# A change to a kernel

A Trainium2 kernel in raw Bass. Each change is traced through the code before it is run; then its result is given, and at the end why.

## The inputs

From the reference program:

~~~python
D_MODEL = 1024
BATCH = 1
SEQ = 256
DEPTH = 2
GRID_W = 64
CTX_LEN = 256
N_BRANCH = 3
BRANCH_W = 1024
Q_BLOCK = 128
EPS = 1e-6
ROPE_BASE = 10000.0
NEG_INF = -1e30
MLA_HEADS = 8
MLA_NOPE = 64
MLA_ROPE = 32
MLA_V = 128
MLA_Q_RANK = 384
MLA_KV_RANK = 256
DIFF_HEADS = 8
DIFF_HD = 64
DIFF_V = 2 * DIFF_HD
SWA_HEADS = 16
SWA_KV_HEADS = 4
SWA_GROUP = SWA_HEADS // SWA_KV_HEADS
SWA_HD = 64
WINDOW = 128
IN_SPLITS = (MLA_Q_RANK, MLA_KV_RANK, MLA_ROPE,
             DIFF_HEADS * 2 * DIFF_HD, DIFF_HEADS * 2 * DIFF_HD, DIFF_HEADS * DIFF_V,
             SWA_HEADS * SWA_HD, SWA_KV_HEADS * SWA_HD, SWA_KV_HEADS * SWA_HD,
             N_BRANCH * BRANCH_W, N_BRANCH * D_MODEL)
D_IN = sum(IN_SPLITS)
DEPTH_2 = 4
N_MIXERS = 3
CHUNK = 128
A_WIDTH = 2 * D_MODEL
A_GROUPS = 8
A_GROUP_DIM = A_WIDTH // A_GROUPS
HEAD_DIM = 128
B_HEADS = D_MODEL // HEAD_DIM
B_PATTERNS = ((128, 1), (512, 4), (2048, 16))
N_B_GROUPS = len(B_PATTERNS)
B_WIDTH = B_HEADS * HEAD_DIM
def setup_inputs(seed=0):
    out = dict(first_inputs(seed))
    for name, value in second_inputs(seed + 1).items():
        if name != "x":
            out[name + "_2"] = value
    return out
def setup_inputs(seed=0):
    import zlib
    import numpy as np
    out = dict(_drawn_inputs(seed))
    spreads = {}
    factors = {'b_mod': 3.304,
     'norm_g': 3.666,
     'mla_q_norm': 8.0,
     'mla_kv_norm': 8.0,
     'diff_subln': 6.383,
     'swa_sink': 8.0,
     'b_q_gain_2': 5.345,
     'b_k_gain_2': 6.35}
    for name, (base, spread) in spreads.items():
        noise = np.random.default_rng([zlib.crc32(name.encode()), seed]).standard_normal(out[name].shape)
        drawn = base * np.exp(spread * noise) if base else spread * noise
        out[name] = __import__('jax').numpy.asarray(drawn.astype(out[name].dtype))
    for name, factor in factors.items():
        out[name] = (out[name] * factor).astype(out[name].dtype)
    return out
~~~

## The kernel

This version passes the check below. Parts that the changes do not touch are left out, as marked.

~~~python
import math
from contextlib import ExitStack
import concourse.bass as bass
import numpy as np
from concourse import mybir
F32 = mybir.dt.float32
F32R = mybir.dt.float32r
ALU = mybir.AluOpType
ACT = mybir.ActivationFunctionType
AX_X = mybir.AxisListType.X
P = 128
D = 1024
KD = D // P
CTX_TILES = (0, 1)
LAT_TILES = (2, 3)
ALL_TILES = CTX_TILES + LAT_TILES
# ... lines 17 to 23 left out
OFF_SQ, OFF_SKV, OFF_Z, OFF_GM = 3744, 4768, 5280, 8352
# ... lines 25 to 29 left out
PART_SLOTS = 4
KT = 2
LAG = 3
PV_LAG = LAG + 2
# ... lines 34 to 39 stand in the diff
                     ("gain2", 32), ("final_norm", 8)):
    VEC[_name] = _at
    _at += _rows
# ... lines 43 to 48 stand in the diff
        self.sems, self.count, self.seen = {}, {}, {}
    def sem(self, name):
        if name not in self.sems:
            self.sems[name] = self.ctx.enter_context(self.nc.semaphore(name))
        return self.sems[name]
    def up(self, name, key=None):
        self.count[name] = self.count.get(name, 0) + 1
        self.seen[name, key] = (name, self.count[name])
        return self.sem(name), 1
    def same(self, name, key, other):
        self.seen[name, key] = (other, self.count[other])
    def emptying(self, name, key, job):
        self.seen[name, key] = ("emptied", job)
    def at(self, name, key=None):
        if not self.known:
            return self.sem(name), 1
        other, value = self.known[name, key]
        if other == "emptied":
            return self.emptied(value)
        return self.sem(other), value
# ... lines 69 to 74 left out
    def filled(self, key):
        b, n = self.bank(key)
        return self.sem(f"bank{b}_filled"), n
# ... lines 78 to 80 left out
    def empties(self, key):
        return self.sem(f"bank{self.bank(key)[0]}_emptied"), 1
class Unit:
    def __init__(self, kind, key, tiles, left, src, rows, col, width, **more):
        self.kind, self.key, self.tiles, self.left, self.width = kind, key, tiles, left, width
        kt = rows // P
        self.chunks = [(src, k, min(KT, kt - k), col, width) for k in range(0, kt, KT)]
# ... lines 88 to 118 stand in the diff
        steps[n] = ("gemm", steps[n][1], before)
    owed = []
    def modulation_due():
        while owed:
            steps.append(("modulation",) + owed.pop(0))
    def mod(l, j):
        place(modulation_unit(l, j))
# ... lines 126 to 128 left out
    for l in (0, 1):
        qt = ALL_TILES if l == 0 else LAT_TILES
        w_in = ("w_in", l)
# ... lines 132 to 155 left out
        for j in range(2):
            pend.append(gemm("mla_q", ("uq", l, j), qt, ("c", l), ("mla_w_uq", l), QR, 384 * j, 384, j=j))
            with_turn(pend.pop(0))
        steps.append(("attend_first", l, 0, qt))
        if l == 0:
            steps.append(("small",))
# ... lines 162 to 188 stand in the diff
        for name, col, tiles in (("dq", OFF_DQ, qt), ("dk", OFF_DK, ALL_TILES)):
            for j in range(2):
                pend.append(gemm("rope", (name, l, j), tiles, ("h", l), w_in, D, col + 512 * j, 512, j=j, name=name))
                if len(pend) > 1:
                    with_turn(pend.pop(0))
# ... lines 194 to 293 left out
C_PART = {"q": ("qc", slice(0, QR), 0), "kv": ("kvc", slice(QR, QR + KVR), 4)}
# ... lines 295 to 307 left out
def program(nc, dram, out, known):
    ctx = ExitStack()
    with ctx:
        S = Signals(nc, ctx, known)
        steps, chunks, to_split = plan()
        units = [s[1] for s in steps if s[0] == "gemm"]
        top = [(nc.sbuf_base + 63) // 64 * 64]
        def place(name, shape, dt=F32, at=None):
            size = 4 * int(np.prod(shape[1:]))
            where = top[0] if at is None else at
            if at is None:
                top[0] += (size + 31) // 32 * 32
            return nc.alloc_sbuf_tensor_at(name, shape, dt, offset=where)
        X_AT = top[0]
# ... lines 322 to 325 left out
        RAW = place("w_raw", [P, RAW_SLOTS, KT, 512])
        WH_AT = top[0]
        WH = place("w_high_part", [P, PART_SLOTS, KT, 512], F32R)
        WL = place("w_low_part", [P, PART_SLOTS, KT, 512], F32R)
        MORE = place("w_raw_more", [P, 2 * PART_SLOTS, KT, 512], at=WH_AT)
# ... lines 331 to 336 stand in the diff
        top[0] += 5 * K16
        QT = place("q_turned", [P, 8, 512], at=R)
        KTT = place("k_turned", [P, 8, 512], at=R + K16)
        QH = place("q_high", [P, 8, 512], F32R, at=R)
        KH = place("k_high", [P, 8, 512], F32R, at=R + K16)
        QL_ACC = place("q_low_by_acc", [P, 8, 512], F32R, at=R + 4 * K16)
# ... lines 343 to 352 left out
        YH = place("y_high", [P, KD, 512], F32R, at=R)
        YL = place("y_low", [P, KD, 512], F32R, at=R + K16)
        MC = place("mla_c", [P, 4, QR + KVR + ROT], at=R + 3 * K16 + 20480)
        CH = place("c_high", [P, 5, 512], F32R, at=R + 3 * K16)
        CL = place("c_low", [P, 5, 512], F32R, at=R + 3 * K16 + 10240)
        XN = place("x_normed", [P, 4, D], at=R + 3 * K16)
        G = place("g", [P, 4, D], at=R + 2 * K16)
        GATE = place("gate", [P, 2, D], at=H_AT)
        GATE_LAT = place("gate_lat", [P, KD, 512], at=H_AT)
        AH = place("acc_high", [P, KD, 512], F32R, at=H_AT + K16)
        AL = place("acc_low", [P, KD, 512], F32R, at=R + 3 * K16)
        JUNK4 = place("update_junk", [P, 4, D], at=R)
        JUNK = place("squares_junk", [P, 2, D], at=R)
        U = place("a_u", [P, 2, 2048], at=R)
        VV = place("a_v", [P, 2, 2048], at=R + K16)
        WIDEH = place("wide_high", [P, 16, 256], F32R, at=R + 2 * K16)
        WIDEL = place("wide_low", [P, 16, 256], F32R, at=R + 3 * K16)
        GAIN = place("a_gain_row", [P, 2048], at=R + 4 * K16)
        WS = place("a_ws", [P, 8, P], at=R + 4 * K16 + 8192)
        WST = place("a_ws_turned", [P, 8, P], at=R + 4 * K16 + 12288)
        QTB = place("b_q_turned", [P, NBG, BH, 256], at=R)
        KTB = place("b_k_turned", [P, NBG, BH, 256], at=R + 24576)
# ... lines 375 to 379 left out
        XC = place("c_x", [P, 2, 2048], at=R)
        YC = place("c_y", [P, 2, 2048], at=R + K16)
        MT = place("c_pool_matrix", [P, 4, 384], at=R + 4 * K16)
        IDENT = place("ident", [P, P])
        ONES = place("ones", [P, P])
# ... lines 385 to 388 left out
        VCOL = place("vec_cols", [P, NVEC])
        VCOL2 = place("vec2_cols", [P, NVEC2])
        CCOL = place("cond_cols", [P, 2 * KD])
        COND = place("cond", [P, KD, 2])
        SIGC = place("cond_sigmoid", [P, KD, 2])
        UNUSED = place("table_results", [P, 32])
        MODV = place("mod_cols", [P, 2, 24, 2])
        HA = place("h_scale", [P, 2, KD, 2])
# ... lines 397 to 403 left out
        NM = place("neg_max", [P, 8, 2])
        LS = place("row_sums", [P, 2, 2, 16])
        ES = place("sink_exp", [P, 2, 16])
        RL = place("row_inverse", [P, 2, 2, 16])
# ... lines 408 to 410 left out
        STAT = place("stats", [P, 3, 32])
        BST = place("b_stats", [P, 4, 3, 4])
        ROWS = place("vec_rows", [P, 3, P], at=R + 4 * K16)
        TRIL = SMASK[:, 0, :]
        assert top[0] <= nc.sbuf_usable_end, (top[0], nc.sbuf_usable_end)
        banks = [ctx.enter_context(nc.psum_tensor(f"bank{b}", [P, 512], F32)) for b in range(8)]
        POOL = {"wide": (0, 1, 2, 3), "turn": (4, 5), "out": (6, 7), "turn4": (4, 5, 6, 7)}
        def stage(n):
            return STG[:, 512 * (n % 4):512 * (n % 4) + 512]
        def probs_at(r, i):
            return stage(i) if r == 1 else STG[:, 512 * ((i + 4) % 6):512 * ((i + 4) % 6) + 512]
        def spare(n):
            return STG[:, 2048 + 512 * (n % 2):2560 + 512 * (n % 2)]
        def ps(key):
            return banks[S.bank(key)[0]]
# ... lines 426 to 435 left out
        staged = [(s[1], t) for s in steps if s[0] == "gemm" and s[1].kind in
                  ("mla_q", "mla_kv", "rope", "swa_k", "b_qk") for t in s[1].tiles]
        stage_no = {(u.key, t): n for n, (u, t) in enumerate(staged)}
        busy = [step for step in steps if step[0] not in ("modulation", "small")]
        before_norm = {before[1].key for before, step in zip(busy, busy[1:]) if before[0] == "gemm" and
                       step[0] in ("norm", "mla_norm")}
# ... lines 442 to 447 stand in the diff
                return RAW[:, c], (S.sem(f"w_landed{c}"), 16)
            if c < extra:
                return MORE[:, c - RAW_SLOTS], (S.sem(f"more_landed{c - RAW_SLOTS}"), 16)
            n = (c - extra) % RAW_SLOTS
            return RAW[:, n], (S.sem(f"w_landed{n}"), 16 * ((c - extra) // RAW_SLOTS + 2))
# ... lines 453 to 506 left out
        def items(l, r, qt):
            return [(t, h) for t in qt for h in range(HEADS[r])]
        def by_vector(u, n):
            return u.kind in ("b_qk", "mla_kv") or (n % 2 == 1 and u.kind == "mla_q")
        def parted(u, t):
            l, cols = u.key[1], slice(P * t, P * t + P)
# ... lines 513 to 528 left out
        def _(sp):
            def rows(name, src, at, count, which):
                sp.dma_start(ROWS[at:at + count, which, :], src).then_inc(S.sem("cond_landed"), 16)
# ... lines 532 to 538 stand in the diff
            rows("c_ctx", dram["c_ctx"].rearrange("(k p) -> k p", p=P), 0, KD, 2)
            rows("c", dram["c"].rearrange("a (k p) -> (a k) p", p=P), KD, KD, 2)
            sp.dma_start(IDENT[:, :], dram["k_ident"]).then_inc(S.sem("ident_landed"), 16)
            for c in range(RAW_SLOTS):
                weights(c)
            for t in ALL_TILES:
                x = dram["ctx"] if t in CTX_TILES else dram["x"]
                sp.dma_start(X[:, t, :], x[0, P * (t % 2):P * (t % 2) + P, :]).then_inc(S.sem(f"x{t}_landed"), 16)
            for c in range(RAW_SLOTS, len(chunks)):
                weights(c)
            for t in LAT_TILES:
                for j in range(2):
                    sp.wait_ge(*S.at("x_updated", (5, t, j)))
                sp.dma_start(out[0, P * (t - 2):P * (t - 2) + P, :], X[:, t, :]).then_inc(S.sem("stored"), 16)
            sp.wait_ge(S.sem("stored"), 32)
        @block.gpsimd
        def _(pool):
            nc.gpsimd.memset(ONES[:, :], 1.0).then_inc(*S.up("ones"))
# ... lines 557 to 559 left out
                load(ROWS[at:at + count, which, :], src, "rows_landed")
            def load_window(l, qt):
                for t in qt:
# ... lines 563 to 568 stand in the diff
            rows("kv_norm", dram["mla_kv_norm"].rearrange("l (k p) -> (l k) p", p=P), VEC["kv_norm"], 4, 0)
            rows("subln", dram["diff_subln"], VEC["subln"], 2, 0)
            rows("gain2", dram["norm_gain_2"].rearrange("l (k p) -> (l k) p", p=P), VEC["gain2"], 32, 0)
# ... lines 572 to 576 left out
            pool.wait_ge(*S.at("w_low", to_split[1]))
            for n in range(2):
                load(CSH[:, n, :, :], dram["k_rope_hd"][n].rearrange("(t p) f -> p t f", p=P), "tables_landed")
                load(CSM[:, n, :, :], dram["k_rope_mla"][n].rearrange("(t p) f -> p t f", p=P), "tables_landed")
                load(CSB[:, n, :, :], dram["k_rope_b"][n].rearrange("(t p) f -> p t f", p=P), "tables_landed")
            for l in range(2):
# ... lines 583 to 597 stand in the diff
                x = dram["ctx"] if t in CTX_TILES else dram["x"]
                load(X[:, t, :], x[0, P * (t % 2):P * (t % 2) + P, :], f"x{t}_back")
            load_window(1, LAT_TILES)
# ... lines 601 to 626 left out
        def _(pe):
# ... lines 628 to 633 left out
            def take(pool, key):
                b = POOL[pool][turns[pool] % len(POOL[pool])]
                turns[pool] += 1
                if uses[b]:
                    pe.wait_ge(*S.nth(f"bank{b}_emptied", uses[b]))
                uses[b] += 1
                S.use_bank(key, b, uses[b])
                return b
            def fills(b):
                return S.up(f"bank{b}_filled")
            def once(event):
                sem, value = event
                if (str(sem), value) not in waited:
                    waited.add((str(sem), value))
                    pe.wait_ge(sem, value)
# ... lines 649 to 651 left out
            def gemm(u, turned):
# ... lines 653 to 662 left out
                for n, (src, k0, kt, col, width) in enumerate(u.chunks):
# ... lines 664 to 678 left out
                    pe.wait_ge(*S.at("w_low", c))
                    slot = part_of[c] % PART_SLOTS
                    for t in u.tiles:
# ... lines 682 to 684 left out
                        for kk in range(kt):
# ... lines 686 to 692 left out
                            mm = pe.matmul(o, low, wh, start=False, stop=(k == u.kt - 1))
                        if n == len(u.chunks) - 1:
                            mm.then_inc(*fills(b))
                            if t == u.tiles[-1]:
# ... lines 697 to 704 stand in the diff
                c = u.at[n]
                k0 = u.chunks[n][1]
                raw, landed = landing(c)
                pe.wait_ge(*landed)
                once(left_ready(u.left, k0))
                if pool == "wide":
                    once(S.at("banks_cleared"))
                if n == 0:
                    rider_bank[0] = take(pool, (u.key, 0))
                b = rider_bank[0]
                last = n == len(u.chunks) - 1
                for kk in range(KT):
                    for half in range(2):
                        a = 32 * (2 * kk + half)
                        mm = pe.matmul(banks[b][a:a + 2, 0:256], COND[:, k0 + kk, :],
                                       raw[:, kk, 256 * half:256 * half + 256], start=(n == 0), stop=last)
                if last:
                    mm.then_inc(*fills(b))
                    S.same("w_used", c, f"bank{b}_filled")
                else:
                    mm.then_inc(*S.up("w_used", c))
            def turn(key, parts, pool="turn", after=()):
# ... lines 727 to 729 left out
                for src, col in parts:
                    p, m = src.shape
                    mm = pe.transpose(banks[b][0:m, col:col + p], src, IDENT[0:p, 0:p])
                mm.then_inc(*fills(b))
# ... lines 734 to 737 left out
            def condition():
                pe.wait_ge(S.sem("cond_landed"), 32)
                pe.wait_ge(S.sem("ident_landed"), 16)
                turn("cond", [(ROWS[0:2 * KD, 2, :], 0)])
# ... lines 742 to 749 stand in the diff
                b = take(pool, ("turn", "mod", l, j))
                for f in range(4):
                    mm = pe.matmul(banks[b][:, 2 * f:2 * f + 2], MODROW[0:98, P * (f % 2):P * (f % 2) + P],
                                   SEL[0:98, f // 2, :], start=True, stop=True)
                mm.then_inc(*fills(b))
# ... lines 755 to 771 left out
                          [(("turn", "c", l, k), [(MC[:, t, P * k:P * k + P], P * t) for t in tiles], "turn4",
                            [("c_normed", (l, part))]) for k in C_PIECES[part]])
# ... lines 774 to 791 left out
            def attend(l, r, qt, start=FIRST, stop=None):
                todo = items(l, r, qt)
                width = VALUE[r]
                for i in range(start, stop or len(todo)):
                    if i < len(todo):
# ... lines 797 to 799 left out
                        if r == 0:
                            b = take("turn4" if i < FIRST else "wide", ("s", l, r, t, h, 0))
                            pe.matmul(banks[b][:, 0:nk], QT[0:MQ, h, P * t:P * t + P], KTT[0:MQ, h, 0:nk],
                                      start=True, stop=True).then_inc(*fills(b))
                        elif r == 1 or h % 2 == 0:
# ... lines 805 to 816 left out
                            for m, b in enumerate(two):
                                a = slice(64 * m, 64 * m + 64)
                                pe.matmul(banks[b][:, 0:nk], q_high[a], kl[a], start=False,
                                          stop=True).then_inc(*fills(b))
# ... lines 821 to 825 left out
                    if i >= PV_LAG:
# ... lines 827 to 838 left out
                        for n, kt in enumerate(kts):
                            mm = pe.matmul(banks[open_bank][:, width * gn:width * gn + width],
                                           pt[:, P * n:P * n + P], V[:, kt, vcol:vcol + width],
                                           start=(n == 0), stop=(n == len(kts) - 1))
                        if gn == GROUP[r] - 1:
                            mm.then_inc(*fills(open_bank))
                            S.same("pt_used", (l, r, n_item), f"bank{open_bank}_filled")
                        else:
                            mm.then_inc(*S.up("pt_used", (l, r, n_item)))
# ... lines 848 to 860 left out
            def gates(l, kinds):
                for s in kinds:
                    for j in range(2):
# ... lines 864 to 867 left out
                        pe.matmul(banks[b][:, :], ONES[:, :], stage(n), start=True, stop=True).then_inc(*fills(b))
# ... lines 869 to 880 left out
            def a_mix(i, j):
# ... lines 882 to 885 left out
                for t in LAT_TILES:
                    for g in range(0, 8, 2):
                        b = take("turn4", ("mix", i, t, g))
                        for q in range(2):
                            mm = pe.matmul(banks[b][:, 256 * q:256 * q + 256], WST[:, g + q, :],
                                           VV[:, t - 2, 256 * (g + q):256 * (g + q) + 256], start=True, stop=True)
                        mm.then_inc(*fills(b))
# ... lines 893 to 904 left out
            def b_scores(i, t, h):
# ... lines 906 to 908 left out
                for g in range(NBG):
                    if g == 2 and t == 3:
                        mm.then_inc(*fills(b))
                        b = take(pool, ("bs", t, h, 1))
                    o = banks[b][:, nk * g:nk * g + nk] if not (g == 2 and t == 3) else banks[b][:, 0:nk]
                    mm = pe.matmul(o, QTB[:, g, h, P * (t - 2):P * (t - 2) + P], KTB[:, g, h, 0:nk],
                                   start=True, stop=True)
                mm.then_inc(*fills(b))
# ... lines 917 to 923 left out
            def b_attend():
# ... lines 925 to 930 left out
                for i in range(FIRST, len(todo) + B_LAG + 1):
# ... lines 932 to 941 left out
                    if i > B_LAG:
# ... lines 943 to 951 left out
                        for q in range(3 * n):
                            mm = pe.matmul(banks[open_bank][:, P * (h % 4):P * (h % 4) + P], pt[:, P * q:P * q + P],
                                           VB[:, q // n, q % n, P * h:P * h + P],
                                           start=(q == 0), stop=(q == 3 * n - 1))
                        if h % 4 == 3:
                            mm.then_inc(*fills(open_bank))
                            S.same("b_pt_used", n_item, f"bank{open_bank}_filled")
                        else:
                            mm.then_inc(*S.up("b_pt_used", n_item))
# ... lines 961 to 967 left out
            def c_pool(q):
# ... lines 969 to 971 left out
                for h in range(2):
                    b = take("turn4", ("turn", "pool", 2 * q + h))
                    for n in range(2):
# ... lines 975 to 978 left out
                        mm = pe.matmul(o[:, P:256], XC[:, 1, c:c + P], MT[:, q, 256:384], start=False, stop=True)
                    mm.then_inc(*fills(b))
# ... lines 981 to 993 left out
        def _(act):
# ... lines 995 to 1006 left out
            def prepare(upto):
                while prepared[0] < min(upto, len(to_split)):
                    n = prepared[0]
                    c = to_split[n]
                    _, _, kt, _, width = chunks[c]
                    raw, landed = landing(c)
                    act.wait_ge(*landed)
                    act.wait_ge(*S.at("w_used", to_split[n - PART_SLOTS] if n >= PART_SLOTS else RAW_SLOTS + n))
                    nc.scalar.activation(WH[:, n % PART_SLOTS, 0:kt, 0:width], raw[:, 0:kt, 0:width],
                                         ACT.Copy).then_inc(*S.up("w_high", c))
                    prepared[0] += 1
# ... lines 1018 to 1023 left out
            def gemm(u, turned):
                if turned and turns_inside(u):
                    prepare(u.plast + PART_SLOTS - 1)
                    turn_qk(turned)
                    turned = None
                if u.kind == "mod":
                    take_modulation(u.key)
# ... lines 1031 to 1037 stand in the diff
                        turn_piece(turned, n)
                if turned:
                    for n in range(len(u.tiles), len(turned.tiles)):
# ... lines 1041 to 1049 stand in the diff
                act.wait_ge(*S.filled((key, 0)))
                if mods:
                    act.wait_ge(*S.filled(("turn",) + mods[-1]))
                mods.append(key)
                nc.scalar.copy(MODROW[0:98, :], ps((key, 0))[0:98, 0:256]).then_inc(*S.empties((key, 0)))
# ... lines 1055 to 1061 left out
            def take_out(u, t):
                w = u.width
                for key in ((u.key, t),):
                    src = ps(key)
                    if u.kind == "update":
                        l, j = u.more["l"], u.more["j"]
                        cols = slice(512 * j, 512 * j + 512)
# ... lines 1069 to 1166 left out
            def condition():
                act.wait_ge(*S.filled("cond"))
                nc.scalar.copy(CCOL[:, :], ps("cond")[:, 0:2 * KD])
                src = ps("cond")[:, 0:2 * KD].rearrange("p (s k) -> p k s", s=2)
                nc.scalar.activation(SIGC[:, :, :], src, ACT.Sigmoid).then_inc(*S.empties("cond"))
# ... lines 1172 to 1175 left out
            def modulation(l, j):
                pass
            def norm(l, tiles):
# ... lines 1179 to 1196 left out
                if l < 2:
                    act.wait_ge(*S.at("x_inverse", l))
                    for half in range(2):
                        cols = slice(512 * half, 512 * half + 512)
                        for t in CTX_TILES:
                            nc.scalar.activation(XN[:, t, cols], X[:, t, cols], ACT.Copy,
                                                 scale=STAT[:, 2, t:t + 1]).then_inc(*S.up("normed_ctx", (l, t, half)))
            def turn_h(l, half):
                for k in range(KD) if half else ():
# ... lines 1206 to 1211 left out
                    if k % 2 == 0:
                        act.wait_ge(*S.filled(key))
                        for s in range(2):
                            last = nc.scalar.activation(dst[:, 256 * s:256 * s + 256],
                                                        ps(key)[:, 256 * s:256 * s + 256], ACT.Identity,
                                                        scale=HA[:, l, k, s:s + 1], bias=MODV[:, l, k, s:s + 1])
# ... lines 1218 to 1238 left out
            def mla_norm(l, part, tiles):
                unit, cols, at = C_PART[part]
# ... lines 1241 to 1247 left out
                act.wait_ge(*S.at("c_variance", (l, part)))
                nc.scalar.activation(STAT[:, 1, at + tiles[0]:at + 4], STAT[:, 1, at + tiles[0]:at + 4],
                                     ACT.Sqrt).then_inc(*S.up("c_deviation", (l, part)))
# ... lines 1251 to 1260 left out
            def turn_piece(u, n):
                width, pieces = qk_parts(u)
                for t in u.tiles[n:n + 1]:
# ... lines 1264 to 1268 left out
                    cols = slice(P * t, P * t + P)
                    if u.kind == "mla_q":
                        j = u.more["j"]
                        nc.scalar.mul(QT[0:MQ, 4 * j:4 * j + 4, cols], src, SCALE[0]).then_inc(*S.empties(key))
                        continue
                    hi, _, scale = parted(u, t)
                    nc.scalar.activation(hi, src, ACT.Copy, scale=scale or 1.0).then_inc(*S.up("turned_high", key))
# ... lines 1276 to 1278 left out
            def attend(l, r, qt, start=FIRST, stop=None):
                todo = items(l, r, qt)
                ring = 4 if r == 1 else 6
                for i in range(start, stop or len(todo) + LAG):
                    if i == len(todo) // 2:
                        prepare(by_key[("z", l, r, 0 if r else 1)].pfirst + PART_SLOTS)
                    if i < len(todo):
# ... lines 1286 to 1289 left out
                        for m in range(MAPS[r]):
# ... lines 1291 to 1293 left out
                            nc.scalar.activation(dst[:, 0:nk], ps(key)[:, 0:nk], ACT.Exp, bias=NM[:, i % 8, m:m + 1],
                                                 scale=-1.0 if r == 2 else 1.0,
# ... lines 1296 to 1298 left out
                        if r == 2:
                            nc.scalar.activation(ES[:, t % 2, h:h + 1], SINK[:, l, h:h + 1], ACT.Exp,
                                                 bias=NM[:, i % 8, 0:1]).then_inc(*S.up("sink_exp", (l, t, h)))
                    if i >= LAG and (r == 1 or (i - LAG) % 2):
                        turned(l, r, todo, i - LAG)
            def turned(l, r, todo, n):
# ... lines 1305 to 1307 left out
                if n >= PT_SLOTS:
                    act.wait_ge(*S.at("pt_used", (l, r, n - PT_SLOTS)))
                act.wait_ge(*S.filled(key))
                slot = n % PT_SLOTS
                nc.scalar.copy(PTS[:, 512 * slot:512 * slot + nk], ps(key)[:, 0:nk]).then_inc(*S.empties(key))
# ... lines 1313 to 1431 left out
        def _(dve):
            v = nc.vector
            prepared = [0]
            spares = [0]
            by_key = {u.key: u for u in units}
            modulated = set()
            def link(ins):
                ins.then_inc(*S.up("vector_step"))
                dve.wait_ge(*S.nth("vector_step", S.count["vector_step"]))
            def prepare(upto):
                while prepared[0] < min(upto, len(to_split)):
                    c = to_split[prepared[0]]
                    _, _, kt, _, width = chunks[c]
                    dve.wait_ge(*S.at("w_high", c))
                    s = prepared[0] % PART_SLOTS
                    raw, _ = landing(c)
                    if prepared[0] < PART_SLOTS:
                        dve.wait_ge(*S.at("w_used", RAW_SLOTS + PART_SLOTS + prepared[0]))
                    v.tensor_tensor(WL[:, s, 0:kt, 0:width], raw[:, 0:kt, 0:width],
                                    WH[:, s, 0:kt, 0:width].bitcast(F32), ALU.subtract).then_inc(*S.up("w_low", c))
                    prepared[0] += 1
            def low(key, dst, src, hi, scale=None):
                dve.wait_ge(*S.at("turned_high", key))
                if scale is None:
                    ins = v.tensor_tensor(dst, src, hi.bitcast(F32), ALU.subtract)
                else:
                    ins = v.scalar_tensor_tensor(out=dst, in0=src, scalar=scale, in1=hi.bitcast(F32),
                                                 op0=ALU.mult, op1=ALU.subtract)
                ins.then_inc(*S.empties(key))
            def rope(dst, src, n, width, cos, sin, after_last_read=None):
# ... lines 1462 to 1474 left out
                return v.tensor_tensor(dst, dst, tmp, ALU.add)
            def gemm(u, turned):
                if turned and turns_inside(u):
                    prepare(u.plast + PART_SLOTS - 1)
                    turn_qk(turned)
# ... lines 1480 to 1486 stand in the diff
                        turn_piece(turned, n)
# ... lines 1488 to 1495 stand in the diff
                for key in ((u.key, t),):
                    src = ps(key)
                    kind = u.kind
                    j = u.more.get("j")
                    cols = slice(512 * j, 512 * j + 512) if j is not None else None
# ... lines 1501 to 1521 left out
                    elif kind == "z" and u.key[2:] == (0, 0):
                        dve.wait_ge(*S.at("z_sigmoid", key))
                        v.tensor_tensor(ACC[:, t, cols], ACC[:, t, cols], src[:, :], ALU.mult).then_inc(*S.empties(key))
# ... lines 1525 to 1551 left out
                    elif kind == "branch":
                        l, r = u.more["l"], u.more["r"]
                        dve.wait_ge(*S.filled(key))
                        dve.wait_ge(*S.emptied((("gm", l, r, j), t)))
                        if r == 0:
                            v.tensor_tensor(ACC[:, t, cols], src[:, :], G[:, t, cols], ALU.mult).then_inc(*S.empties(key))
                            dve.wait_ge(*S.emptied(key))
                        else:
                            v.tensor_tensor(RT[:, :], src[:, :], G[:, t, cols], ALU.mult).then_inc(*S.empties(key))
# ... lines 1561 to 1579 left out
                    elif kind == "add":
                        dve.wait_ge(*S.filled(key))
                        v.tensor_tensor(X[:, t, cols], X[:, t, cols], src[:, :], ALU.add).then_inc(*S.empties(key))
# ... lines 1583 to 1588 left out
                    elif kind == "b_qk":
# ... lines 1590 to 1595 left out
                        v.tensor_scalar(BST[:, slot, 1, :], BST[:, slot, 0, :], 1.0 / P, EPS, ALU.mult,
                                        ALU.add).then_inc(*S.up("b_variance", key))
# ... lines 1598 to 1619 left out
            def rope_in_place(x, n, width, cos, sin, key):
# ... lines 1621 to 1629 left out
                v.tensor_tensor(x, turned, scaled, ALU.add).then_inc(*S.up("staged", key))
# ... lines 1631 to 1638 left out
            def condition():
# ... lines 1640 to 1647 left out
                dve.wait_ge(*S.emptied("cond"))
                src = CCOL[:, :].rearrange("p (s k) -> p k s", s=2)
                v.tensor_tensor(COND[:, :, :], src, SIGC[:, :, :], ALU.mult).then_inc(*S.up("cond"))
            def small():
                dve.wait_ge(S.sem("small_landed"), 16 * 10)
                link(v.tensor_tensor(LAMP[:, :, :, :], LAMV[:, :, 0::2, :], LAMV[:, :, 1::2, :], ALU.mult))
                v.tensor_reduce(LAMS[:, :, :], LAMP[:, :, :, :], AX_X, ALU.add).then_inc(*S.up("lam_sums"))
                dve.wait_ge(*S.at("lam_exp"))
                for l in range(2):
                    lam_init = 0.8 - 0.6 * math.exp(-0.3 * l)
                    link(v.tensor_tensor(NLAM[:, l:l + 1], LAMS[:, l, 1:2], LAMS[:, l, 0:1], ALU.subtract))
                    link(v.tensor_scalar(NLAM[:, l:l + 1], NLAM[:, l:l + 1], -lam_init, None, ALU.add))
                    c = VEC["subln"] + l
                    link(v.tensor_scalar(VCOL[:, c:c + 1], VCOL[:, c:c + 1], 1.0 - lam_init, None, ALU.mult))
                link(v.tensor_scalar(NSINK[:, :, :], SINK[:, :, :], -1.0, None, ALU.mult))
                S.same("small_ready", None, "vector_step")
            def modulation(l, j):
# ... lines 1665 to 1674 stand in the diff
                    modulated.add(("h", l))
                    g = VCOL[:, VEC["norm_g"] + KD * l:VEC["norm_g"] + KD * l + KD].unsqueeze(2).to_broadcast([P, KD, 2])
                    v.scalar_tensor_tensor(out=HA[:, l, :, :], in0=MODV[:, l, KD:2 * KD, :], scalar=1.0, in1=g,
                                           op0=ALU.add, op1=ALU.mult).then_inc(*S.up("h_affine", l))
                if (l, j) == (0, 3):
                    prepare(1)
            def deviation(l, tiles):
# ... lines 1682 to 1685 left out
                v.tensor_scalar(STAT[:, 1, a:b], STAT[:, 0, a:b], 1.0 / D, EPS, ALU.mult,
                                ALU.add).then_inc(*S.up("variance", l))
# ... lines 1688 to 1690 left out
            def norm(l, tiles):
                deviation(l, tiles)
                if l < 2:
                    for half in range(2):
                        cols = slice(512 * half, 512 * half + 512)
# ... lines 1696 to 1742 left out
            def mla_norm(l, part, tiles):
                _, cols, at = C_PART[part]
                a, b = at + tiles[0], at + 4
                dve.wait_ge(*S.at("c_squares", (l, part)))
                v.tensor_scalar(STAT[:, 1, a:b], STAT[:, 0, a:b], 1.0 / (cols.stop - cols.start), EPS, ALU.mult,
                                ALU.add).then_inc(*S.up("c_variance", (l, part)))
                dve.wait_ge(*S.at("c_deviation", (l, part)))
# ... lines 1750 to 1752 left out
                ins.then_inc(*S.up("c_normed", (l, part)))
# ... lines 1754 to 1774 left out
            def turn_piece(u, n):
# ... lines 1776 to 1790 left out
                if u.kind in ("rope", "swa_k"):
                    for t in u.tiles[n:n + 1]:
                        key = ("turn", u.key, t)
                        hi, lo, scale = parted(u, t)
# ... lines 1795 to 1809 left out
            def attend(l, r, qt, start=FIRST, stop=None):
                todo = items(l, r, qt)
                last_in_group = lambda n: todo[n][1] % GROUP[r] == GROUP[r] - 1
                for i in range(start, stop or len(todo) + PV_LAG + 2):
# ... lines 1814 to 1834 left out
                    if r != 1 and LAG <= i < len(todo) + LAG and (i - LAG) % 2 == 0:
# ... lines 1836 to 1839 left out
                        if n >= PT_SLOTS:
                            dve.wait_ge(*S.at("pt_used", (l, r, n - PT_SLOTS)))
                        dve.wait_ge(*S.filled(key))
                        slot = n % PT_SLOTS
                        v.tensor_copy(PTS[:, 512 * slot:512 * slot + nk], ps(key)[:, 0:nk]).then_inc(*S.empties(key))
# ... lines 1845 to 1848 left out
            def combine(l, n, t, h):
# ... lines 1850 to 1857 left out
                v.scalar_tensor_tensor(out=p0, in0=spare(spares[0])[:, 0:nk], scalar=c[:, 1:2], in1=p0,
                                       op0=ALU.mult, op1=ALU.add).then_inc(*S.up("spare_read", ("p1", l, t, h)))
                S.same("probs", (l, 1, t, h), "spare_read")
                spares[0] += 1
            def outputs(l, r, t, g):
# ... lines 1863 to 1867 left out
                sums = LS[:, t % 2, 0, hs]
                if r == 2:
                    dve.wait_ge(*S.at("sink_exp", (l, t, n * g + n - 1)))
                    link(v.tensor_tensor(RL[:, t % 2, 1, hs], sums, ES[:, t % 2, hs], ALU.add))
                    sums = RL[:, t % 2, 1, hs]
# ... lines 1873 to 1894 left out
            def head_norm(l, qt):
                a = 8 * qt[0]
                v.tensor_scalar(STAT[:, 1, a:32], STAT[:, 0, a:32], 1.0 / P, EPS, ALU.mult,
                                ALU.add).then_inc(*S.up("head_variance", l))
# ... lines 1899 to 1901 left out
            def turn_y(l, r, qt):
                a = P * qt[0]
                for k in range(KD):
# ... lines 1905 to 1908 left out
                    low(key, YL[:, k, a:512], ps(key)[:, a:512], YH[:, k, a:512],
                        scale=VCOL[:, col:col + 1] if r == 1 else None)
# ... lines 1911 to 1927 left out
            def final_norm():
# ... lines 1929 to 1933 left out
                for half in range(2):
                    cols = slice(512 * half, 512 * half + 512)
# ... lines 1936 to 1946 left out
            def a_norm(i):
                link(v.tensor_reduce(STAT[:, 2, 0:2], STAT[:, 0, 0:8].rearrange("p (t q) -> p t q", t=2), AX_X, ALU.add))
                v.tensor_scalar(STAT[:, 1, 0:2], STAT[:, 2, 0:2], 1.0 / 2048, EPS, ALU.mult,
                                ALU.add).then_inc(*S.up("a_variance", i))
# ... lines 1951 to 2091 left out
def kernel(**inputs):
# ... lines 2093 to 2101 left out
    _, known = built(None)
    nc, _ = built(known)
    r = _run(nc, [arrays], core_ids=[0])
    return r.results[0]["out_0_dram"]
~~~

## The check

Each version is built for the chip and then run in the instruction-level simulator with its race detector on. The run must end, and the outputs must be finite and agree with the reference within bounds. A version can fail by a data race, a semaphore race, a deadlock, NaN or inf, wrong values, a read of memory that it has not written, or a refusal by the build. The simulator fills memory that was never written with NaN and refuses most reads of bytes that still belong to an earlier tile. The race detector takes semaphore waits and drains, with what follows from them, as order. Queue order serves between TensorE's matmuls and transposes, except in the row-tile case below; on another engine it does not order a compute instruction's write after an earlier compute instruction's read, whatever the distance. It also counts as data races, when nothing orders them, two engines on one PSUM bank and 32-partition quadrant, reads included; two matmuls from different row tiles of one tiling mode into one bank and quadrant; and two Pool instructions in which different Q7 cores both read or both write the same 16 partitions, the cores being counted from each operand's start partition. A wait on an engine's compute instruction covers its earlier compute instructions. Most reads of SBUF or PSUM bytes last written under another tensor's name are refused, padding included.

## Change 1, to the kernel above

~~~diff
--- before.py
+++ after.py
@@ -34,6 +34,11 @@
 PT_SLOTS = 3
 FIRST = 2
 B_LAG = 3
+CARRIERS = (("gm", 0, 0, 0), ("gm", 0, 0, 1), ("t", 0, 0, 0), ("t", 0, 0, 1),
+            ("dq", 0, 0), ("dq", 0, 1), ("dk", 0, 0), ("dk", 0, 1),
+            ("z", 0, 1, 1), ("gm", 0, 1, 0), ("gm", 0, 1, 1), ("t", 0, 1, 0), ("t", 0, 1, 1),
+            ("sk", 0), ("sq", 0, 0), ("sq", 0, 1))
+SUMMED = ((0, 4), (0, 5), (1, 0), (1, 1), (1, 2), (1, 3), (1, 4), (1, 5))
 VEC = {}
 _at = 0
 for _name, _rows in (("b_mod", 48), ("norm_g", 16), ("q_norm", 6), ("kv_norm", 4), ("subln", 2),
@@ -43,6 +48,8 @@
 NVEC = _at
 VEC2 = {"b_s": 0, "c_scale": 16, "b_q": 32, "b_k": 35}
 NVEC2 = 38
+def summed_sides(l, j):
+    return (1,) if l and j > 3 else (0, 1)
 class Signals:
     def __init__(self, nc, ctx, known):
         self.nc, self.ctx, self.known = nc, ctx, known
@@ -88,31 +95,32 @@
         self.kt = kt
         self.more = more
         self.at = []
-        self.rider = None
+        self.riders = []
         self.pfirst = self.plast = None
 def plan():
     steps, chunks, to_split = [], [], []
     def modulation_unit(l, j):
         return Unit("mod", ("mod", l, j), (0,), ("cond",), ("w_mod", l), D, 512 * j, 512)
-    def gemm(*args, rider=None, **more):
-        return place(Unit(*args, **more), rider)
-    def place(u, rider=None):
-        if rider:
-            u.rider = modulation_unit(*rider)
+    def gemm(*args, **more):
+        return place(Unit(*args, **more))
+    riding = [(sums, m) for sums in (modulation_unit(*lj) for lj in SUMMED) for m in range(D // (P * KT))]
+    def place(u):
         u.pfirst = len(to_split)
         for n, chunk in enumerate(u.chunks):
             u.at.append(len(chunks))
             if u.kind != "mod":
                 to_split.append(len(chunks))
             chunks.append(chunk)
-            if rider:
-                u.rider.at.append(len(chunks))
-                chunks.append(u.rider.chunks[n])
+            if u.key in CARRIERS and n % 2:
+                sums, m = riding.pop(0)
+                sums.at.append(len(chunks))
+                u.riders.append((n, sums, m))
+                chunks.append(sums.chunks[m])
         u.plast = len(to_split) - 1
         steps.append(("gemm", u, None))
         modulation_due()
-        if rider:
-            owed.append(rider)
+        if u.riders and u.riders[-1][2] == len(u.riders[-1][1].chunks) - 1:
+            steps.append(("modulation",) + u.riders[-1][1].key[1:])
         return u
     def with_turn(before):
         n = max(n for n, step in enumerate(steps) if step[0] == "gemm")
@@ -162,27 +170,22 @@
         gemm("z", ("z", l, 0, 0), qt, ("h", l), w_in, D, OFF_Z, 512, j=0, l=l, r=0, head=(l, 0, qt))
         with_turn(pend.pop(0))
         def finish(r):
-            riders = {("gm", 0, 0): (0, 4), ("t", 0, 0): (0, 5), ("t", 0, 1): (1, 0), ("z", 1, 1): (1, 1),
-                      ("gm", 1, 0): (1, 2), ("t", 1, 0): (1, 3), ("t", 1, 1): (1, 4),
-                      ("z", 2, 1): (1, 5)} if l == 0 else {}
             if r:
                 gemm("z", ("z", l, r, 0), qt, ("h", l), w_in, D, OFF_Z + D * r, 512, j=0, l=l, r=r, tail=(l, r, qt))
             gemm("z", ("z", l, r, 1), qt, ("h", l), w_in, D, OFF_Z + D * r + 512, 512, j=1, l=l, r=r,
-                 tail=None if r else (l, r, qt), rider=riders.get(("z", r, 1)))
+                 tail=None if r else (l, r, qt))
             for j in range(2):
                 if r == 2 and j == 1:
                     steps.append(("gate_diagonals", l, (0, 1) if l == 0 else (1,)))
                 if j == 1:
                     steps.append(("turn_y", l, r, qt))
-                gemm("gm", ("gm", l, r, j), qt, ("h", l), w_in, D, OFF_GM + D * r + 512 * j, 512, j=j,
-                     rider=riders.get(("gm", r, j)))
+                gemm("gm", ("gm", l, r, j), qt, ("h", l), w_in, D, OFF_GM + D * r + 512 * j, 512, j=j)
             if r == 2:
                 steps.append(("gates", l, (0, 1) if l == 0 else (1,)))
             for j in range(2):
                 if r == 2 and j == 1:
                     steps.append(("turn_acc", l, qt, 0))
-                gemm("branch", ("t", l, r, j), qt, ("y", l, r), ("w_branch", l, r), D, 512 * j, 512, j=j, r=r, l=l,
-                     rider=riders.get(("t", r, j)))
+                gemm("branch", ("t", l, r, j), qt, ("y", l, r), ("w_branch", l, r), D, 512 * j, 512, j=j, r=r, l=l)
         steps.append(("attend", l, 0, qt))
         finish(0)
         pend = []
@@ -331,6 +334,7 @@
         STG = place("stage", [P, 3072])
         PTS = place("probs_turned", [P, 1536])
         MODROW = PTS[:, 1024:1280]
+        MODSUM = PTS[:, 0:1024].rearrange("p (s n) -> p s n", s=2)
         RT = place("rope_tmp", [P, 512])
         R = top[0]
         K16 = 16384
@@ -442,6 +446,7 @@
         def turns_inside(u):
             return len(u.chunks) >= 4
         part_of = {c: n for n, c in enumerate(to_split)}
+        summed = {sums.at[m] for u in units for _, sums, m in u.riders}
         extra = RAW_SLOTS + 2 * PART_SLOTS
         def landing(c):
             if c < RAW_SLOTS:
@@ -532,7 +537,8 @@
             def weights(c):
                 if c >= extra:
                     before = c - RAW_SLOTS if c >= extra + RAW_SLOTS else c - extra
-                    sp.wait_ge(*S.at("w_low" if before in part_of else "w_used", before))
+                    sp.wait_ge(*S.at("w_low" if before in part_of else "mod_added" if before in summed else "w_used",
+                                     before))
                 _, _, kt, _, width = chunks[c]
                 raw, (landed, _) = landing(c)
                 sp.dma_start(raw[:, 0:kt, 0:width], chunk_src(c)).then_inc(landed, 16)
@@ -563,6 +569,36 @@
                     for j in range(2):
                         pool.wait_ge(*S.emptied((("t", l, 1, j), t)))
                 load(WINDOW, dram["k_swa_mask"].rearrange("t p f -> p t f"), "window_landed")
+            def add_modulation(c, sums, m):
+                l, j = sums.key[1:]
+                raw, landed = landing(c)
+                pool.wait_ge(*landed)
+                if m == 0:
+                    pool.wait_ge(*S.at("cond"))
+                    for r in (0, 1):
+                        if (l, j) == SUMMED[4 * r]:
+                            pool.wait_ge(*S.at("pt_used", (0, r, len(items(0, r, ALL_TILES)) - 1)))
+                    if (l, j) != SUMMED[0]:
+                        pool.wait_ge(*S.filled(("turn", "mod") + SUMMED[SUMMED.index((l, j)) - 1]))
+                sides = summed_sides(l, j)
+                for kk in range(KT):
+                    k = KT * m + kk
+                    for s in sides:
+                        part, scale = MODSUM[:, s, :], COND[:, k, s:s + 1]
+                        if k == 0:
+                            ins = nc.gpsimd.tensor_scalar(part, raw[:, kk, :], scale, None, ALU.mult)
+                        else:
+                            pool.wait_ge(*S.at("mod_step", (l, j, s, k - 1)))
+                            ins = nc.gpsimd.scalar_tensor_tensor(out=part, in0=raw[:, kk, :], scalar=scale, in1=part,
+                                                               op0=ALU.mult, op1=ALU.add)
+                        ins.then_inc(*S.up("mod_step", (l, j, s, k)))
+                S.same("mod_added", c, "mod_step")
+                if m == len(sums.chunks) - 1:
+                    S.same("mod_summed", (l, j), "mod_step")
+            def add_modulations(keys):
+                for u in units:
+                    for _, sums, m in u.riders if u.key in keys else ():
+                        add_modulation(sums.at[m], sums, m)
             rows("b_mod", dram["b_mod"].rearrange("l (k p) -> (l k) p", p=P), VEC["b_mod"], 48, 0)
             rows("norm_g", dram["norm_g"].rearrange("l (k p) -> (l k) p", p=P), VEC["norm_g"], 16, 0)
             rows("q_norm", dram["mla_q_norm"].rearrange("l (k p) -> (l k) p", p=P), VEC["q_norm"], 6, 0)
@@ -583,15 +619,19 @@
                 for n, name in enumerate(("diff_lq1", "diff_lk1", "diff_lq2", "diff_lk2")):
                     load(LAMV[:, l, n, :], dram[name][l:l + 1, :].to_broadcast([P, 64]), "small_landed")
                 load(SINK[:, l, :], dram["swa_sink"][l:l + 1, :].to_broadcast([P, SH]), "small_landed")
+            add_modulations(CARRIERS[0:4])
             for t in ALL_TILES:
                 for j in range(2):
                     pool.wait_ge(*S.emptied((("t", 0, 0, j), t)))
             load(acc_spill, ACC[:, :, :].rearrange("p t d -> p (t d)"), "acc_saved")
+            add_modulations(CARRIERS[4:8])
             for m in range(2):
                 pool.wait_ge(*S.filled(("s", 0, 1, ALL_TILES[-1], DH - 1, m)))
             pool.wait_ge(S.sem("acc_saved"), 16)
             load(ACC[:, :, :].rearrange("p t d -> p (t d)"), acc_spill, "acc_back")
+            add_modulations(CARRIERS[8:13])
             load_window(0, ALL_TILES)
+            add_modulations(CARRIERS[13:])
             for h in (SH - 2, SH - 1):
                 pool.wait_ge(*S.filled(("s", 0, 2, ALL_TILES[-1], h, 0)))
             for t in ALL_TILES:
@@ -697,8 +737,6 @@
                                 S.same("w_used", c, f"bank{b}_filled")
                         elif t == u.tiles[-1]:
                             mm.then_inc(*S.up("w_used", c))
-                    if u.rider:
-                        ride(u.rider, n)
                 if turned and not turns_inside(u):
                     turn_qk(turned)
             def ride(u, n, pool="out"):
@@ -742,8 +780,19 @@
             def small():
                 pass
             def modulation(l, j):
-                if l or j > 2:
-                    select(l, j, "wide" if (l, j) == (0, 3) else "turn")
+                if l or j > 3:
+                    sum_up(l, j)
+                elif j > 2:
+                    select(l, j, "wide")
+            def sum_up(l, j):
+                pe.wait_ge(*S.at("mod_summed", (l, j)))
+                once(S.at("ones"))
+                b = take("turn", ("turn", "mod", l, j))
+                for f in range(4):
+                    for s in summed_sides(l, j):
+                        mm = pe.matmul(banks[b][:, 2 * f + s:2 * f + s + 1], MODSUM[:, s, P * f:P * f + P],
+                                       ONES[:, 0:1], start=True, stop=True)
+                mm.then_inc(*fills(b))
             def select(l, j, pool):
                 once(S.emptied((("mod", l, j), 0)))
                 once(S.at("selection"))
@@ -1031,7 +1080,7 @@
                     if u.key == ("mod", 0, 3):
                         prepare(1)
                     return
-                prepare(u.plast + (3 if u.rider else PART_SLOTS))
+                prepare(u.plast + PART_SLOTS)
                 for n, t in enumerate(u.tiles):
                     take_out(u, t)
                     if turned:
@@ -1041,9 +1090,6 @@
                         turn_piece(turned, n)
                 if u.key in before_norm:
                     prepare(u.plast + PART_SLOTS + 1)
-                if u.rider:
-                    take_modulation(u.rider.key)
-                    prepare(u.plast + PART_SLOTS)
                 if u.key[0] == "z" and u.key[2:] == (0, 0):
                     load_table(ACT.Exp)
             def take_modulation(key):
@@ -1480,7 +1526,7 @@
                     turned = None
                 if u.kind == "mod":
                     return
-                prepare(u.plast + (3 if u.rider else PART_SLOTS))
+                prepare(u.plast + PART_SLOTS)
                 for n, t in enumerate(u.tiles):
                     take_out(u, t)
                     if turned:
@@ -1488,8 +1534,6 @@
                 if turned:
                     for n in range(len(u.tiles), len(turned.tiles)):
                         turn_piece(turned, n)
-                if u.rider:
-                    prepare(u.plast + PART_SLOTS)
                 if u.key in before_norm:
                     prepare(u.plast + PART_SLOTS + 1)
             def take_out(u, t):
@@ -1665,10 +1709,11 @@
                 key = ("turn", "mod", l, j)
                 dve.wait_ge(*S.filled(key))
                 f = VEC["b_mod"] + 24 * l + 4 * j
+                sides = slice(summed_sides(l, j)[0], 2)
                 bias = VCOL[:, f:f + 4].unsqueeze(2).to_broadcast([P, 4, 2])
                 cols = MODV[:, l, 4 * j:4 * j + 4, :]
-                v.tensor_tensor(cols, ps(key)[:, 0:8].rearrange("p (f s) -> p f s", s=2), bias,
-                                ALU.add).then_inc(*S.empties(key))
+                v.tensor_tensor(cols[:, :, sides], ps(key)[:, 0:8].rearrange("p (f s) -> p f s", s=2)[:, :, sides],
+                                bias[:, :, sides], ALU.add).then_inc(*S.empties(key))
                 dve.wait_ge(*S.emptied(key))
                 modulated.add((l, j))
                 if all((l, q) in modulated for q in range(4)) and ("h", l) not in modulated:
~~~

### Trace

1. Hunks, in order.
- Constants: `CARRIERS` (16 unit keys), `SUMMED` (8 pairs), `summed_sides`.
- `Unit`/`plan`: `rider` becomes `riders`. Odd chunks of a carrier are followed by one modulation chunk, and the "modulation" step comes right after the carrier that completes a sum.
- `finish`: the rider arguments go.
- `MODSUM`: a view of `PTS[:, 0:1024]`.
- `summed`, and the SP ring's wait on "mod_added".
- Pool: `add_modulation`, `add_modulations` and four calls, with semaphore `mod_step`.
- PE: the riders' call of `ride` leaves `gemm`; `sum_up` uses a "turn" bank (4 or 5).
- ACT and DVE: `prepare(u.plast + PART_SLOTS)` always; rider evacuation goes.
- DVE `modulation`: only `sides` is written.

2. Counting the riders. Each printed carrier has D=1024 rows, so `kt`=8 and `KT`=2 give chunks n=0..3, and `n % 2` picks 1 and 3. Sixteen carriers give 32 riders if `sk` and `sq` also have 1024 rows; `riding` holds 8×(1024//256)=32. The definitions of `sk` and `sq` are left out. Trips: (0,4) takes m=0,1 in gm(0,0,0) and m=2,3 in gm(0,0,1). A middle one, (1,2), spans z(0,1,1) and gm(0,1,0). The last, (1,5), spans the two `sq` units. The step is added when m equals 3, once per sum. `with_turn` searches for the last "gemm" step, so a "modulation" step behind it does no harm, and `busy` drops that kind.

3. Raw ring. Is a slot refilled while Pool still reads it? SP waits for "mod_added" when `before in summed`. `S.same("mod_added", c, "mod_step")` records the count after kk=1's last side, and a wait on a Pool instruction covers its earlier ones. Pool itself does `pool.wait_ge(*landed)` first. The next DMA on that slot's semaphore follows "mod_added", so no later increment can meet Pool's wait. Closed. PE no longer reads these chunks, so dropping their "w_used" loses no reader.

4. Pool arithmetic. At k=0 `tensor_scalar(part, raw, scale, None, mult)` writes `MODSUM[:, s, :]`, [128,512] fp32. k=1..7 read and write it by `scalar_tensor_tensor`. Each waits on `("mod_step", (l, j, s, k - 1))`, its own predecessor. The two sides occupy disjoint columns. All operands start at partition 0, so each Q7 core keeps its own partitions. Every operand is SBUF, which Pool may touch; `scale` is a [P,1] fp32 column of `COND`, covered by the wait on "cond". Whether the builder accepts `nc.gpsimd.scalar_tensor_tensor` is not decided by any line; the Trainium skill does not say. It describes Pool as running elementwise two-input code from SBUF, so only the opcode's availability remains a small risk. Count of `mod_step`: six sums of 16 and two of 8, 112.

5. Is `PTS` still in use by attention when Pool first writes? For (0,4), m=0 waits `pt_used (0, 0, 31)`: items are 4 tiles × 8 heads. That is PE's last read of probabilities in branch 0; PE waited for the ACT and DVE copies, so those writes are ordered as well. (1,2)=`SUMMED[4]` waits `pt_used (0, 1, 31)` likewise. Between sums, m=0 waits for `filled(("turn","mod")+previous)`, so PE has read the old sums. `MODROW` is columns 1024:1280, disjoint from 0:1024.

6. The reverse: attention 1 writes slots 0 and 1 with no `pt_used` wait when n<3. Could it overwrite (1,1)'s sums? ACT does `act.wait_ge(*S.filled(key))` on the turned probabilities. That transpose stands behind `sum_up(1,1)` on PE provided attention 1's turns follow dk(0,1). The skill's TensorE page says matmuls start and complete in program order, so the wait covers `sum_up`, which itself waited on "mod_summed". `attend_first` stops at `FIRST`=2, below `LAG`=3, so it writes no `PTS`. The same argument serves (1,5) before attention 2. The step placement for branches 1 and 2 is left out; the printed gates fit it. Closed as far as printed.

7. Deadlock through Pool order. Calls: carriers 0:4, wait for t(0,0,j) emptied, save; 4:8, wait for scores of branch 1, restore; 8:13, window; 13:. Does a dq rider hold up t(0,0,1)'s emptying? DVE first runs `prepare(u.plast + 4)`, needing next-unit splits 0,1,2. Relative to t(0,0,1)'s first chunk at 0, the order is 0,1,r2,3,4,r5,6,7,r8,9. Landing position 9 needs 9-RAW_SLOTS freed. Rider r8 would have to be freed only with a one-slot ring, and `prepare` at start reads w_used of `RAW_SLOTS + PART_SLOTS`, so the ring is a real one, though its size is left out. Rider r5 belongs to t(0,0,1), summed in the earlier call. Closed.

8. Same question at t(0,1,1) and `load_window`, which stands between m=1 and m=2 of (1,4). The window wait needs t(0,1,1) emptied. DVE reaches it after modulation (1,3), whose riders gm(0,1,1) and t(0,1,0) lie in 8:13, before the window. `sum_up(1,4)` is only queued after `sk`, behind t(0,1,1) on PE. No cycle. For m=0 of (0,5), Pool waits for `sum_up(0,4)`, which follows gm(0,0,1), earlier in chunk order. The `pt_used (0,0,31)` wait falls under z(0,0,1)'s `tail`, earlier than gm. In mid-attention, `prepare` of z(0,1,0) needs dk riders released; call 4:8 precedes Pool's wait for scores.

9. `prepare` widened from 3 to `PART_SLOTS`. ACT's last trip is n=plast+3 and waits "w_used" of split plast-1, PE's second-last chunk of the current unit. PE reaches it using the already emptied "wide" banks and parts already split, without take-out of this unit. DVE follows "w_high". Both engines changed alike. No wait turns back on itself.

10. `sum_up`. `MODSUM[:, s, P*f:P*f+P]` is the stationary [128,128], `ONES[:, 0:1]` the moving column; out is [128,1] at column 2f+s. Sum over partitions of Σk raw·cond is the projection; feature 512j+128f+p lands where `MODV[:, l, 4*j+f, s]` expects it. Each matmul has `start=True, stop=True`; the skill's PSUM page says the flag clears bits over the bank, not data, and nothing accumulates across these columns. `ONES` is covered by `once(S.at("ones"))`. `take("turn")` waits for the bank's previous emptying, and DVE empties it in `modulation` after `filled`. No shared-bank conflict.

11. Side 0 of layer 1. For (1,4) and (1,5) only s=1 is summed, so bank columns 2f are stale. DVE slices with `[:, :, sides]`, slice(1,2), on source, bias and destination, so they are not read. `MODV[:, 1, 16:24, 0]` stays unwritten. Is it read? `HA` takes only `KD:2 * KD` (j=2,3), and "gate_diagonals" and "gates" for l=1 use `(1,)`. The shift entries j=0,1 get both sides. No NaN found.

12. Removed waits. `take_modulation` stays for plain "mod" units; riders no longer write `MODROW`, so its chain on `mods` ends at (0,3). Its read by `select` precedes attention's transposes on PE. Nothing that remains depended on rider evacuation: ACT no longer waits on "out" banks for riders, and PE no longer takes them for riders.

13. Weighing. No certain fault follows. The riskiest new access is Pool's write of `MODSUM` over the probability slots, closed by `S.at("pt_used", (0, r, ...))` on the way in and PE's in-order `filled` on the way out. Residual risks are a Pool opcode refusal, and placement in left-out lines. The forecast is a pass.

Verdict before the run: it passes the check (chance of passing: 77 in 100).

### Result

The version was refused by the build.

~~~text
ValueError: I-1359: Engine Pool is invalid for TensorScalarPtr instruction. Must be DVE. A scalar_tensor_tensor runs only on the Vector engine (DVE), and the compiler refuses the program. Use nc.vector.scalar_tensor_tensor
  line 560, in program: @block.gpsimd
  line 622, in _: add_modulations(CARRIERS[0:4])
  line 601, in add_modulations: add_modulation(sums.at[m], sums, m)
  line 592, in add_modulation: ins = nc.gpsimd.scalar_tensor_tensor(out=part, in0=raw[:, kk, :], scalar=scale, in1=part,
~~~

## Trying a fix

The message says that a scalar_tensor_tensor is refused on Pool, since it runs only on DVE. Step 4 of the trace left this open as an opcode risk. All four frames fall in the Pool block, and the last, at line 592, is the `else` branch that change 1 added for k=1..7 of each sum. The `tensor_scalar` of k=0 stands before it and was passed by the builder. A repair has to keep the multiply and the add on Pool as two operations, so the product needs 512 fp32 columns of its own. `PTS[:, 1024:1536]` is free then: the m=0 waits cover all probability slots, and `MODROW` there is last read by the select of (0,3). One product area serves both sides, so every operation after k=0 has to wait for the one before it. No other printed Pool line uses this operation.

~~~diff
--- before.py
+++ after.py
@@ -336,4 +336,5 @@
         MODROW = PTS[:, 1024:1280]
         MODSUM = PTS[:, 0:1024].rearrange("p (s n) -> p s n", s=2)
+        MODPROD = PTS[:, 1024:1536]
         RT = place("rope_tmp", [P, 512])
         R = top[0]
@@ -589,7 +590,9 @@
                             ins = nc.gpsimd.tensor_scalar(part, raw[:, kk, :], scale, None, ALU.mult)
                         else:
-                            pool.wait_ge(*S.at("mod_step", (l, j, s, k - 1)))
-                            ins = nc.gpsimd.scalar_tensor_tensor(out=part, in0=raw[:, kk, :], scalar=scale, in1=part,
-                                                               op0=ALU.mult, op1=ALU.add)
+                            pool.wait_ge(*S.nth("mod_step", S.count["mod_step"]))
+                            nc.gpsimd.tensor_scalar(MODPROD, raw[:, kk, :], scale, None,
+                                                    ALU.mult).then_inc(*S.up("mod_step"))
+                            pool.wait_ge(*S.nth("mod_step", S.count["mod_step"]))
+                            ins = nc.gpsimd.tensor_tensor(part, part, MODPROD, ALU.add)
                         ins.then_inc(*S.up("mod_step", (l, j, s, k)))
                 S.same("mod_added", c, "mod_step")
~~~

Pool now issues only `tensor_scalar`, already accepted at k=0, and an elementwise add. The waits order product, add and reuse of `MODPROD`; attention's slot 2 is written again only behind PE's `sum_up`. No space is added, and `mod_step` rises from 112 to 210. The rounding of each term is small. The remaining risks are a left-out use of those `PTS` columns, and a race or deadlock in the change that the refusal hid. A pass is likelier. Chance of passing: 78 in 100.

The patched version passed the check.

The run confirms that Pool's `tensor_scalar` and `tensor_tensor` build, and that sums made with them and `MODPROD` pass; it was not a run on a chip. The patch cures the fault for the check and keeps the sums on Pool, at 98 more instructions. "every operation after k=0 has to wait" is false of each sum's first product, which has no such need. A repair did not have to keep the multiply and the add on Pool: the message itself names `nc.vector.scalar_tensor_tensor`. That the `PTS` columns are free rested partly on left-out lines.

## Why change 1 failed

The deciding rule is the build's: `scalar_tensor_tensor` is an operation of the Vector engine alone, so shapes, memory and waits play no part. Before the change nothing met it, because PE formed the modulation products by matmul in `ride`, and the printed `scalar_tensor_tensor` calls, as in `low` and `modulation`, were issued on `v`.

On a chip. The build refuses this version, so no program exists and nothing reaches a chip.

The trace in hindsight. Step 4 reached the deciding line and let it go. It wrote that whether the builder accepts `nc.gpsimd.scalar_tensor_tensor` "is not decided by any line", and step 13 kept "a Pool opcode refusal" only as a residual risk.

What it leaned on was that the Trainium skill, in its page "GPSIMD Engine Reference", shows Pool running two-input elementwise code. That page's example is a `TENSOR_TENSOR` add, and one accepted operation does not vouch for another that takes a per-partition scalar and a second tensor together. Legal memory, partitions and dtype were checked, and they do not settle whether the engine has the operation.

The printed code gave a warning though no proof: every `scalar_tensor_tensor` printed there before the change is issued on `v`, as in `low`, `modulation` and `combine`, and the printed Pool compute is a `memset`. That called for a lower chance than 77.

The counts in steps 2, 4 and 9 hold on recount. The refusal left the ordering arguments of steps 5 to 8 untested. The patched version keeps the riders, the carriers and the four Pool calls, and its pass showed no second fault in them.

To carry over. When a change moves arithmetic to another engine, check each new call's operation against what that engine accepts, apart from its operands; here a `scalar_tensor_tensor` on Pool is refused by the build, and can be put on the Vector engine or be split into operations that Pool accepts.
